# A change to a kernel

A Trainium2 kernel in Tile. Each change is traced through the code before it is run; then its result is given, and at the end why.

## The inputs

From the reference program:

~~~python
D_MODEL = 1024
BATCH = 1
SEQ = 512
DEPTH = 1
DEC_BATCH = 8
DEC_SEQ = 8
PAST_LEN = 4096
PAGE_SIZE = 128
P_DIM = 256
H_A = 4
DH_A = 64
E_A = 2 * DH_A
H_R = 4
K_R = 128
V_R = 128
HGRN_CHUNK = 32
Q_BLOCK = 128
N_GROUPS = 4
EXPERTS_PER_GROUP = 4
N_EXPERTS = N_GROUPS * EXPERTS_PER_GROUP
TOP_K = 2
D_EXPERT = 256
ROPE_THETA = 10000.0
EPS = 1e-6
NEG_INF = -1e30
ATT_WIDTH = H_A * E_A
REC_WIDTH = H_R * V_R
IN_WIDTHS = (2 * H_A * DH_A, 2 * H_A * DH_A, H_A * E_A, H_R * K_R, H_R * K_R, H_R * V_R, H_R * V_R, D_MODEL, D_MODEL)
D_IN = sum(IN_WIDTHS)
kernel_name = 'diffattn_hgrn2_hmoe_hybrid_step'
~~~

The reference program's inputs, by name, type and shape:

~~~text
x_prompt: float32 [1, 512, 1024]
x_sample: float32 [8, 8, 1024]
p_prompt: float32 [1, 1, 512, 256]
p_sample: float32 [1, 8, 8, 256]
cache_k: float32 [1, 320, 128, 4, 2, 64]
cache_v: float32 [1, 320, 128, 4, 128]
state_hgrn: float32 [1, 8, 4, 128, 128]
page_table: int32 [8, 32]
g_mix: float32 [1, 1024]
w_in: float32 [1, 1024, 5632]
lam: float32 [1, 4, 64]
g_subln: float32 [1, 128]
lb_param: float32 [2, 512]
g_rec: float32 [1, 128]
w_branch_a: float32 [1, 512, 1024]
w_branch_r: float32 [1, 512, 1024]
w_out: float32 [1, 1024, 1024]
g_ffn: float32 [1, 1024]
w_route_group: float32 [1, 1024, 4]
b_route_group: float32 [1, 4]
w_route_expert: float32 [1, 1024, 16]
b_route_expert: float32 [1, 16]
w_exp_gate: float32 [1, 16, 1024, 256]
w_exp_up: float32 [1, 16, 1024, 256]
w_exp_down: float32 [1, 16, 256, 1024]
g_ple: float32 [1, 1024]
w_ple_gate: float32 [1, 1024, 1024]
w_ple: float32 [1, 256, 1024]
g_final: float32 [1024]
~~~

## The kernel

This version passes the check below. Parts that the changes do not touch are left out, as marked.

~~~python
from collections import defaultdict
from contextlib import ExitStack
import numpy as np
import concourse.bass as bass
import concourse.tile as tile
from concourse import mybir
F32 = mybir.dt.float32
F32R = mybir.dt.float32r
BF = mybir.dt.bfloat16
I32 = mybir.dt.int32
AF = mybir.ActivationFunctionType
ALU = mybir.AluOpType
AX = mybir.AxisListType
PSUM = bass.MemoryType.PSUM
D = 1024
SEQ = 512
NB = 8
T = 8
NT = SEQ + NB * T
HALF = NT // 2
PAST = 4096
PAGE = 128
NPG = PAST // PAGE
H = 4
DH = 64
E = 128
C = 32
EPS = 1e-6
NEG = -1e30
NE = 16
DE = 256
MAXOV = 8
NTL = NE + MAXOV
ISD = 0.125
LAM_INIT = 0.2
TOK = [(0, 128), (128, 128), (256, 128), (384, 128), (512, 64)]
def _consts():
    p = np.arange(128)
    c = {}
    pos = np.concatenate([np.arange(SEQ), np.tile(PAST + np.arange(T), NB)]).astype(np.float32)
# ... lines 41 to 43 left out
    c["sin"] = np.sin(ang) * np.where(p % 64 < 32, -1.0, 1.0)[:, None]
    c["ident"] = np.eye(128)
    c["causal"] = np.where(p[None, :] <= p[:, None], 0.0, NEG)
    s, t = p[:, None], p[None, :]
# ... lines 48 to 59 left out
    hh, low, tt = p // 32, p % 32 < 16, (p % 32) // 2
    c["emat"] = np.concatenate([np.arange(4)[:, None] == hh[None, :], np.zeros((124, 128))], 0)
    c["esel"] = (np.arange(4)[None, :] == hh[:, None]) & low[:, None]
    ht = np.arange(32)
# ... lines 64 to 75 left out
        c[f"rep{dh}"] = m
    return {k: np.asarray(v, np.float32) for k, v in c.items()}
CONST = _consts()
CA = ["cos", "sin"]
CR = ["rep0", "rep1"]
CC = ["upper", "lane128", "iota128"]
CB = [k for k in CONST if k not in CA + CR + CC]
COFF = {}
for _grp in (CA, CR, CC, CB):
    _o = 0
    for _k in _grp:
        COFF[_k] = (_o, CONST[_k].shape[1])
        _o += CONST[_k].shape[1]
ORDER = [("kv", h) for h in range(4)] + [("r", h) for h in range(4)]
def _in_cols():
    base = {"q": 0, "k": 512, "v": 1024, "qr": 1536, "fr": 2048, "ir": 2560, "gr": 3072, "ga": 3584, "gg": 4608}
    order = [("q", h) for h in range(4)]
    for x in ORDER:
        order += [("k", x[1]), ("v", x[1])] if x[0] == "kv" else [(w, x[1]) for w in ("fr", "qr", "ir", "gr")]
    order += [("gg", m) for m in range(8)] + [("ga", m) for m in range(8)]
    return order, [base[w] + j * 128 for w, j in order]
IN_ORDER, IN_COLS = _in_cols()
IN_AT = {x: i for i, x in enumerate(IN_ORDER)}
CHUNKS = [("in", i) for i in range(44)] + [("br", i) for i in range(8)] + [("out", i) for i in range(8)]
CH_AT = {x: i for i, x in enumerate(CHUNKS)}
SM = {}
_o = 0
for _k, _n in (("g_mix", 8), ("g_subln", 1), ("g_rec", 1), ("lb", 8), ("g_ffn", 8)):
    SM[_k] = (_o, _n)
    _o += _n
NSM = _o
def wkey(tl):
    return ("e", tl) if tl < NE else ("f", tl - NE)
def _morder():
    r = []
    for tl in range(NE):
        r += [wkey(tl) + (0,), wkey(tl) + (1,)] + ([wkey(tl - 1) + (2,)] if tl else [])
        if tl == 4:
            r.append(("pl",))
    return r + [wkey(NE - 1) + (2,)] + [wkey(NE) + (c,) for c in range(3)] + [("pg", c) for c in range(4)]
MORDER = _morder()
class Event:
    def __init__(self):
        self.t = None
class Lane:
    def __init__(self, gen, prio, t=0.0):
        self.gen, self.prio, self.t, self.wait, self.done, self.eng = gen, prio, t, None, Event(), None
def _free(ap):
    return int(np.prod(ap.shape[1:]))
class Engine:
    def __init__(self, k, eng, cost):
        self.k, self.eng, self.cost, self.clk = k, eng, cost, 0.0
    def __getattr__(self, name):
        f = getattr(self.eng, name)
        def g(*a, **kw):
            lane = self.k.lane
            if "dma" in name:
                out = kw.get("out", a[0] if a else None)
                d = self.k.dma
                d.clk = max(d.clk, lane.t, self.k.pe.clk) + int(np.prod(out.shape)) * 4 / 350e3
                lane.t, lane.eng = d.clk + 2.0, None
            else:
                hop = 0.0 if lane.eng is None else (0.0 if self is self.k.pe else 0.06) if lane.eng is self else 0.2
                self.clk = max(self.clk, lane.t + hop) + self.cost(name, a, kw)
                lane.t, lane.eng = self.clk, self
            return f(*a, **kw)
        return g
def _cost_pe(name, a, kw):
    out, lhs, rhs = a[0], a[1], a[2]
    if name == "transpose":
        return 0.109
    m, n = _free(lhs), _free(rhs)
    if rhs.dtype == F32R:
        return 0.212 if m > 64 and n <= 128 else n / 2400 + 0.003
    if rhs.dtype == F32:
        if m <= 32:
            return max(0.066, n / 2050)
        return n / 600 + 0.004 if n >= 128 or m <= 64 else 0.425
    return max(n / 2400, 0.03)
def _cost_dve(name, a, kw):
    n = _free(kw.get("in_", a[1]) if name.startswith("reduce") or name == "tensor_reduce" else a[0])
    return 0.07 + n * (0.00104 if name not in ("reciprocal", "tensor_tensor_scan") else 0.0021)
def _cost_act(name, a, kw):
    return 0.05 + _free(a[0]) * 0.00088 + (0.2 if "accum_out" in kw else 0.0)
class NC:
    pass
class Kern:
    def __init__(self, tc, a, o):
# ... lines 164 to 166 left out
        nc = self.nc = NC()
        nc.raw = r
        self.dma = Engine(self, None, None)
        nc.tensor = self.pe = Engine(self, r.tensor, _cost_pe)
# ... lines 171 to 174 left out
        self.lanes, self.lane = [], None
        self.cap, self.used = {}, {}
        self.sure, self.held = {"qkv": 2, "attn": 5, "hgrn": 3}, 0
    def spawn(self, gen, prio):
        l = Lane(gen, prio, self.lane.t if self.lane else 0.0)
        self.lanes.append(l)
        return l.done
    def run_lanes(self, until=None):
        while self.lanes if until is None else any(e.t is None for e in until):
            ok = [l for l in self.lanes if self.can(l)]
            if not ok:
                raise RuntimeError(f"lanes stuck: {[(l.gen.__name__, l.wait) for l in self.lanes]} {self.used}")
            now = [l for l in ok if l.t <= self.pe.clk]
            if now:
                l = min(now, key=lambda x: x.prio)
            else:
                l = min(ok, key=lambda x: x.t)
                self.pe.clk = l.t
            self.lane = l
# ... lines 194 to 200 left out
    def can(self, l):
        w = l.wait
        if w is None:
            return True
        if isinstance(w, Event):
            if w.t is None:
                return False
            l.t = max(l.t, w.t)
            l.wait = None
            return True
        return self.used[w[0]] + (w[1]() if callable(w[1]) else w[1]) <= self.cap[w[0]]
    def set(self, ev):
        ev.t = self.lane.t
    def free(self, tag, n=1):
        self.used[tag] -= n
        assert self.used[tag] >= 0
    def take(self, tag):
        self.used[tag] += 1
        assert self.used[tag] <= self.cap[tag], tag
    def pool(self, st, name, tags, **kw):
        p = st.enter_context(self.tc.tile_pool(name=name, bufs=1, **kw))
        for k, v in tags.items():
            self.cap[k], self.used[k] = v, 0
            self.pools[k] = p
    def tl(self, tag, shape, dt=F32):
        self.n += 1
        self.take(tag)
        return self.pools[tag].tile(list(shape), dt, name=f"{tag}_{self.n}", tag=tag, bufs=self.cap[tag])
    def f(self, dt=F32, w=NT):
        return self.tl("F", [128, w], dt)
    def t(self, pool, shape, dt=F32, tag=None):
        self.n += 1
        return pool.tile(list(shape), dt, name=f"{tag}_{self.n}", tag=tag)
    def small(self, shape, dt=F32, tag="sm"):
        self.n += 1
        w = int(np.prod(shape[1:]))
        return self.pS.tile(list(shape), dt, name=f"{tag}_{self.n}", tag=f"{tag}{w}", bufs=8 if tag == "sm" and w <= 16 else 4 if tag == "oh" else 1 if tag in ("al", "w", "wx", "d") else 2)
    def cb(self, k):
        o, n = COFF[k]
        return (self.constc if k in CC else self.constb)[:, o:o + n]
    def aside(self, f):
        t, eng = self.lane.t, self.lane.eng
        f()
        e, self.lane.t, self.lane.eng = self.lane.t + 0.2, t, eng
        return e
    def split(self, hi, lo, src):
        self.nc.scalar.copy(hi, src)
        self.nc.vector.tensor_tensor(lo, src, hi.bitcast(F32), op=ALU.subtract)
    def rsqrt(self, x, shape):
        nc = self.nc
        ti = self.small(shape, I32, "ni")
        y = self.small(shape, F32, "ny")
        tm = self.small(shape, F32, "nt")
        nc.vector.tensor_scalar(ti, x.bitcast(I32), 1, None, op0=ALU.logical_shift_right)
        nc.vector.tensor_scalar(y.bitcast(I32), ti, -1, 0x5F3759DF, op0=ALU.mult, op1=ALU.add)
        for _ in range(3):
            nc.vector.tensor_tensor(tm, x, y, op=ALU.mult)
            nc.vector.scalar_tensor_tensor(tm, tm, -0.5, y, op0=ALU.mult, op1=ALU.mult)
            nc.vector.scalar_tensor_tensor(y, tm, 1.5, y, op0=ALU.add, op1=ALU.mult)
        return y
    def rstd(self, ss, n, shape):
        x = self.small(shape, F32, "nx")
        self.nc.vector.tensor_scalar(x, ss, 1.0 / n, EPS, op0=ALU.mult, op1=ALU.add)
        return self.rsqrt(x, shape)
# ... lines 265 to 287 left out
        scr = self.small([128, DH])
# ... lines 289 to 301 left out
        lb = self.smalls[:, SM["lb"][0]:SM["lb"][0] + 8].rearrange("p (a h) -> p a h", a=2)
# ... lines 303 to 319 left out
        nc.vector.tensor_scalar(hg, self.smalls[:, SM["g_rec"][0]:SM["g_rec"][0] + 1], 0.5, None, op0=ALU.mult)
# ... lines 321 to 324 left out
        self.smalls = self.t(self.pK, [128, NSM], F32, "smalls")
# ... lines 326 to 344 left out
        self.lane.t = 0.0
        pss = self.tl("aux", [128, 8])
        def square(k):
            nc.scalar.activation(xr[k], xr[k], AF.Square)
        def add(k):
            nc.vector.tensor_tensor(xr[k - 1], xr[k - 1], xr[k], op=ALU.add)
# ... lines 351 to 356 left out
            def parts():
                nc.scalar.activation(h, xr[k], AF.Copy, scale=g)
                if k:
                    self.aside(lambda: square(k - 1))
                nc.vector.scalar_tensor_tensor(l, xr[k], g, h.bitcast(F32), op0=ALU.mult, op1=ALU.subtract)
                self.set(self.xev[k])
                if k and k % 2 == 0:
                    self.aside(lambda: add(k - 1))
# ... lines 365 to 367 left out
        self.lane.t = e
# ... lines 369 to 387 left out
            nc.vector.tensor_scalar(dg, self.cb("ident"), r[:, i:i + 1], None, op0=ALU.mult)
# ... lines 389 to 398 left out
    def lane_setup(self):
        yield self.cbev
        self.setup_pages()
        self.set(self.kvgo)
        yield self.rbev
        yield from self.setup_rest()
        self.set(self.setev)
    def issue_w(self, j):
        i, c = j // 2, slice(j % 2 * 512, j % 2 * 512 + 512)
        raw = self.tl("raw", [128, 512])
        src = self.a["w_" + CHUNKS[i][0]][CHUNKS[i][1]]
        e = self.aside(lambda: self.nc.sync.dma_start(raw, src[:, c]))
        self.wraw.append(raw)
        self.wrev[j].t = e
    def lane_wdma(self):
        nc = self.nc
        yield self.go
        for j in range(2, 120):
            yield ("raw", 1)
            self.issue_w(j)
            if j == 3:
                self.cosT, self.sinT = self.f(), self.f()
                nc.gpsimd.dma_start(self.cosT, self.a["consta"][:, 0])
                nc.gpsimd.dma_start(self.sinT, self.a["consta"][:, 1])
# ... lines 423 to 443 left out
        sl = [slice(0, HALF), slice(HALF, NT)]
        c = CH_AT["in", i]
        yield self.wev[2 * c]
        hi, lo = (x.rearrange("p (k c) -> p k c", k=8) for x in self.wsp[c])
# ... lines 448 to 479 left out
    def lane_late(self, i, z, a, b):
        yield self.rbev
        self.nc.vector.tensor_tensor(z[:, a:b], z[:, a:b], self.rb[:, a:b], op=ALU.mult)
        self.set(self.zev[i])
    def lane_main(self):
        for i in range(44):
            yield from self.in_proj(i)
        self.free("H", 8)
        yield from self.branches()
        yield from self.out_proj()
    def to_tok(self, z, tok, tail):
        nc = self.nc
        ident = self.cb("ident")
        yield ("aux", 2)
        p1, p2 = self.tl("aux", (128, 4, 128)), self.tl("aux", (128, 128))
        for i in range(4):
            nc.tensor.transpose(p1[:, i], z[:, i * 128:(i + 1) * 128], ident)
        nc.tensor.transpose(p2[:64], z[:, 512:], ident)
        nc.scalar.copy(tok, p1)
        nc.vector.tensor_copy(tail, p2[:64])
        self.free("aux", 2)
    def rope(self, x, c0, c1, sh):
        nc = self.nc
        rot = self.rot[:, :_free(x)]
        rv = rot if sh is None else rot.rearrange("p (h n) -> p h n", h=sh)
        tab = lambda t: t[:, c0:c1] if sh is None else t[:, None, c0:c1].to_broadcast([128, sh, c1 - c0])
        for i in range(4):
            j = i ^ 1
            nc.scalar.copy(rv[32 * i:32 * i + 32], x[32 * j:32 * j + 32])
        nc.vector.tensor_tensor(x, x, tab(self.cosT), op=ALU.mult)
        nc.vector.tensor_tensor(rv, rv, tab(self.sinT), op=ALU.mult)
        nc.vector.tensor_tensor(x, x, rv, op=ALU.add)
# ... lines 512 to 594 left out
    def lane_mid(self, waits, st):
# ... lines 596 to 600 left out
        self.pT = self.ctx.enter_context(self.tc.tile_pool(name="pT", bufs=1, side="right"))
# ... lines 602 to 638 left out
        nc.scalar.activation(s, s, AF.Exp, scale=ISD)
# ... lines 640 to 647 left out
        nc.tensor.transpose(pt, s, self.cb("ident"))
# ... lines 649 to 700 left out
            nc.tensor.matmul(pm, m1, self.cb("ident"), start=True, stop=True)
# ... lines 702 to 708 left out
            nc.tensor.matmul(pb, mb, self.cb("ident")[:4, :4], start=True, stop=True)
# ... lines 710 to 757 left out
    def lane_batches(self):
        yield self.newev
        yield self.setev
        for b in range(NB):
            yield self.accev[b]
            yield self.stev[4 * b + 3]
            yield from self.finish_batch(b)
            self.set(self.finev[b])
# ... lines 766 to 768 left out
        on = self.small([128, 128])
# ... lines 770 to 777 left out
        sm, sl = self.statm[:, b % 2], self.statl[:, b % 2]
# ... lines 779 to 784 left out
        nc.scalar.activation(al, al, AF.Exp, scale=ISD)
        yield
        w = self.small([4, 5, 16], F32, "w")
        nc.vector.tensor_tensor(w, al, sl, op=ALU.mult)
# ... lines 789 to 822 left out
            nc.tensor.transpose(p, yo, self.cb("ident"))
# ... lines 824 to 829 left out
    def hgrn_setup(self):
        nc = self.nc
        self.at = [self.t(self.pR, [128, 128], F32, f"at{i}") for i in range(2)]
        self.at8 = self.t(self.pR, [64, 64], F32, "at8")
        self.qem = self.t(self.pR, [128, NB, 32], F32, "qem")
        self.d1 = self.t(self.pR, [128, NT], F32, "d1")
        for x in (*self.at, self.at8, self.qem, self.d1):
            nc.gpsimd.memset(x, 0.0)
    def split_y(self, b, h):
        yield ("Hy", 1)
        hl = self.tl("Hy", [128, 2, NT], F32R)
        y = self.y[b, h]
        if b:
            self.split(hl[:, 0], hl[:, 1], y)
        else:
            self.split(hl[:, 0, :SEQ], hl[:, 1, :SEQ], y[:, :SEQ])
            self.split(hl[:, 0, SEQ:], hl[:, 1, SEQ:], self.yas[:, h])
        self.free("F")
        self.ysp[b, h] = hl
        self.set(self.yev[b, h])
    def branches(self):
        nc = self.nc
        sl = [slice(0, HALF), slice(HALF, NT)]
        self.mg = []
        for b in (1, 0):
            for m in range(8):
                i = CH_AT["br", (1 - b) * 4 + m // 2]
                yield self.wev[2 * i + 1]
                hi, lo = (x.rearrange("p (m k c) -> p m k c", m=2, k=4)[:, m % 2] for x in self.wsp[i])
                gr = self.z[28 + m]
                g = gr if b else self.z[36 + m]
                for n in range(2):
                    yield ("in", 1)
                    ps = self.tl("in", [128, 512])
                    for k in range(4):
                        yield self.yev[b, k]
                        yh, yl = self.ysp[b, k][:, 0], self.ysp[b, k][:, 1]
                        nc.tensor.matmul(ps[:, :HALF], hi[:, k], yh[:, sl[n]], start=k == 0, stop=False)
                        nc.tensor.matmul(ps[:, :HALF], hi[:, k], yl[:, sl[n]], start=False, stop=False)
                        nc.tensor.matmul(ps[:, :HALF], lo[:, k], yh[:, sl[n]], start=False, stop=k == 3)
                    self.aside(lambda: nc.vector.scalar_tensor_tensor(g[:, sl[n]], g[:, sl[n]], 1.0, ps[:, :HALF], op0=ALU.add, op1=ALU.mult))
                    self.free("in")
                if m % 2:
                    self.free("hi")
                    self.free("lo")
                if b == 0:
                    yield ("F", 2)
                    h, l = self.f(F32R), self.f(F32R)
                    def merge():
                        nc.vector.tensor_tensor(g, g, gr, op=ALU.add)
                        nc.scalar.activation(h, g, AF.Copy, scale=0.5)
                        nc.vector.scalar_tensor_tensor(l, g, 0.5, h.bitcast(F32), op0=ALU.mult, op1=ALU.subtract)
                    e = self.aside(merge)
                    self.free("F", 2)
                    self.mg.append((h, l))
            self.free("Hy", 4)
        self.lane.t = e
    def rows_setup(self):
        nc, a = self.nc, self.a
        W = self.tt
# ... lines 890 to 894 left out
        nc.gpsimd.dma_start(self.constc, a["constc"])
        g0 = SM["g_ffn"][0]
        nc.vector.tensor_tensor(wr, wr, self.smalls[:, g0:g0 + 8, None].to_broadcast([128, 8, 32]), op=ALU.mult)
        cbf = W("cbf", 2, 128, dt=BF)
        nc.vector.tensor_copy(cbf[:, 0], self.cb("upper"))
# ... lines 900 to 908 left out
        nc.vector.memset(self.lg[64:, 4], 0.0)
    def grow_load(self, i):
        g = self.tl("H", [128, D])
        e = self.aside(lambda: self.nc.sync.dma_start(g, self.a["grows"][i:i + 1, :].to_broadcast([128, D])))
        self.grow[i] = g
        return e
    def out_proj(self):
# ... lines 916 to 921 left out
        yield ("H", 1)
        self.grow_load(0)
        self.rows_setup()
        for j in range(2):
# ... lines 926 to 941 left out
            self.free("Hy", 6)
            self.free("hi")
            self.free("lo")
        self.free("F", 16)
    def lane_route(self, i):
# ... lines 947 to 949 left out
        for j in range(2):
# ... lines 951 to 954 left out
            hT.append(self.f(w=512))
            self.aside(lambda: nc.scalar.activation(hT[j][:n], xs, AF.Square, accum_out=self.ssq[:n, i, j:j + 1]))
            yield ("aux", 1)
            p = self.tl("aux", (128, 4, 128))
            for k in range(4):
                nc.tensor.transpose(p[:, k, :n], xs[:, k * 128:k * 128 + 128], self.cb("ident")[:n, :n])
            nc.scalar.copy(hT[j].rearrange("p (k t) -> p k t", k=4)[:, :, :n], p[:, :, :n])
            self.free("aux")
        t = self.lane.t
        ss = self.small([128, 1], F32, "ssr")[:n]
        nc.vector.tensor_tensor(ss, self.ssq[:n, i, 0:1], self.ssq[:n, i, 1:2], op=ALU.add)
        r = self.rstd(ss, D, [n, 1])
        t, self.lane.t = self.lane.t, t
        yield ("aux", 1)
        pl = self.tl("aux", (128, 32))
        for k in range(8):
            nc.tensor.matmul(pl[:n], hT[k // 4][:, (k % 4) * 128:(k % 4) * 128 + n], self.wr[:, k], start=k == 0, stop=k == 7)
        self.lane.t = max(self.lane.t, t)
        yield
        nc.vector.scalar_tensor_tensor(self.lg[:n, i], pl[:n], r, self.brow[:n], op0=ALU.mult, op1=ALU.add)
        self.free("aux")
        self.free("F", 2)
        self.set(self.lgev[i])
        yield ("H", 1)
        hf = self.tl("H", [128, D])
        def end():
            nc.vector.scalar_tensor_tensor(hf[:n], x1[:n], r, self.grow[0][:n], op0=ALU.mult, op1=ALU.mult)
            nc.sync.dma_start(self.hf_d[t0:t0 + n, :], hf[:n])
        self.aside(end)
        self.free("H")
        self.routed += 1
        if self.routed == 5:
            self.free("H")
    def lane_mdma(self):
        a = self.a
        yield self.midev
        for key in MORDER[:-4]:
            if key == ("pl",):
                yield from self.mload(key, a["w_pl"].rearrange("p k n -> p (k n)"))
            elif key[0] == "e":
                _, e, c = key
                yield from self.mload(key, a["w_gu"][e, c] if c < 2 else a["w_dn"][e])
            elif key[2] == 0:
                yield self.ovev
                yield from self.lane_further(0)
        for c in range(4):
            yield from self.mload(("pg", c), a["w_pg"][c])
    def lane_msplit(self, keys):
        for key in keys:
            yield self.mrev[key + (0,)]
            yield ("mw", 2)
            hi, lo = self.tl("mw", [128, 2048], F32R), self.tl("mw", [128, 2048], F32R)
            for c in range(2):
                yield self.mrev[key + (c,)]
                sl = slice(c * 1024, c * 1024 + 1024)
                self.split(hi[:, sl], lo[:, sl], self.mraw[key + (c,)])
                self.free("mr")
            self.mw[key] = (hi, lo)
            self.set(self.mwev[key])
    def lane_mx(self, tiles):
        nc = self.nc
        yield self.slev
        for tl in tiles:
            if tl == NE:
                yield self.slev2
            yield ("X", 1)
            x = self.tl("X", [128, D])
            nc.gpsimd.indirect_dma_start(out=x, out_offset=None, in_=self.hf_d,
                                         in_offset=bass.IndirectOffsetOnAxis(ap=self.slots[:, tl:tl + 1], axis=0))
            self.xg[tl] = x
            self.set(self.xgev[tl])
            self.lane.t -= 1.5
    def lane_mt(self, tiles):
        nc = self.nc
        for tl in tiles:
            yield self.xgev[tl]
            yield ("xs", 1)
            x = self.xg[tl]
            xs = self.tl("xs", [128, 2, 8, 128], F32R)
            for g in range(2):
                yield ("tp", 1)
                p = self.tl("tp", (128, 4, 128))
                for k in range(4):
                    c0 = (4 * g + k) * 128
                    nc.tensor.transpose(p[:, k], x[:, c0:c0 + 128], self.cb("ident"))
                self.split(xs[:, 0, 4 * g:4 * g + 4], xs[:, 1, 4 * g:4 * g + 4], p)
                self.free("tp")
            self.free("X")
            self.xs[tl] = xs
            self.set(self.xsev[tl])
    def lane_gu(self, tiles):
        nc = self.nc
        for tl in tiles:
# ... lines 1048 to 1066 left out
            def act():
                nc.scalar.activation(hid[:, 0], ps[:, :DE], AF.Tanh, scale=0.5)
                nc.vector.scalar_tensor_tensor(hid[:, 0], hid[:, 0], 1.0, ps[:, :DE], op0=ALU.add, op1=ALU.mult)
                nc.vector.scalar_tensor_tensor(hid[:, 1], hid[:, 0], 0.5, ps[:, DE:], op0=ALU.mult, op1=ALU.mult)
# ... lines 1071 to 1074 left out
    def lane_dn(self, tiles):
        nc = self.nc
        for tl in tiles:
# ... lines 1078 to 1082 left out
            for k in range(2):
                nc.tensor.transpose(p[:, k], hid[:, k * 128:k * 128 + 128], self.cb("ident"))
            yield ("hs", 1)
            hs = self.tl("hs", [128, 2, 2, 128], F32R)
            self.split(hs[:, 0], hs[:, 1], p)
            self.free("tp")
            self.free("hd")
# ... lines 1090 to 1092 left out
            for c in range(2):
                yield ("dn", 1)
                ps = self.tl("dn", [128, 512])
                for k in range(2):
# ... lines 1097 to 1099 left out
                    nc.tensor.matmul(ps, hs[:, 1, k], wh, start=False, stop=k == 1)
                t = self.aside(lambda: (nc.scalar.copy if c else nc.vector.tensor_copy)(y[:, c * 512:c * 512 + 512], ps))
                self.free("dn")
            self.free("mw", 2)
# ... lines 1104 to 1108 left out
        self.lane.t = t
    def moe_lanes(self, tiles, x=True):
        if x:
            self.spawn(self.lane_mx(tiles), 1)
        self.spawn(self.lane_mt(tiles), 2)
        self.spawn(self.lane_gu(tiles), 4)
        return self.spawn(self.lane_dn(tiles), 3)
    def lane_further(self, j):
        a = self.a
        e = self.nc.raw.values_load(self.ovx[0:1, j:j + 1], engines=[mybir.EngineType.SP], min_val=0, max_val=NE - 1)
        for c in range(3):
            src = a["w_gu"][bass.ds(e, 1), c] if c < 2 else a["w_dn"][bass.ds(e, 1)]
            yield from self.mload(("f", j, c), src.rearrange("o p n -> (o p) n"))
    def lane_ple_input(self):
        nc, a = self.nc, self.a
        yield ("H", 3)
        rp = self.tl("H", [128, 2, NT])
        hi, lo = self.tl("H", [128, 2, NT], F32R), self.tl("H", [128, 2, NT], F32R)
        nc.sync.dma_start(rp, a["pT"])
        yield
        self.split(hi, lo, rp)
        yield self.mwev[("pl",)]
        ws = [x.rearrange("p (k n) -> p k n", k=2) for x in self.mw[("pl",)]]
        for i, (t0, n) in enumerate(TOK):
            o = self.tl("po", [128, D])
            for j in range(2):
                yield ("dn", 1)
                ps = self.tl("dn", [128, 512])
                sl = slice(j * 512, j * 512 + 512)
                for k in range(2):
                    nc.tensor.matmul(ps[:n], hi[:, k, t0:t0 + n], ws[0][:, k, sl], start=k == 0, stop=False)
                    nc.tensor.matmul(ps[:n], hi[:, k, t0:t0 + n], ws[1][:, k, sl], start=False, stop=False)
                    nc.tensor.matmul(ps[:n], lo[:, k, t0:t0 + n], ws[0][:, k, sl], start=False, stop=k == 1)
                self.aside(lambda: nc.scalar.copy(o[:n, sl], ps[:n]))
                self.free("dn")
            self.pw.append(o)
        self.free("H", 3)
        self.free("mw", 2)
    def lane_finish(self, i):
        nc = self.nc
        t0, n = TOK[i]
        x, pw = self.x1[i], self.pw[i]
        ys = []
        yield ("R", 2)
        for c in range(2):
            y = self.tl("R", [128, D])
            nc.gpsimd.indirect_dma_start(out=y[:n], out_offset=None, in_=self.y_d,
                                         in_offset=bass.IndirectOffsetOnAxis(ap=self.rows[:n, c * 5 + i:c * 5 + i + 1], axis=0))
            self.lane.t -= 1.5
            ys.append(y)
        self.lane.t += 1.5
        yield
        for c in range(2):
            nc.vector.scalar_tensor_tensor(x[:n], ys[c][:n], self.wt[:n, i, c:c + 1], x[:n], op0=ALU.mult, op1=ALU.add)
        hp = ys[0]
        ss = self.small([128, 1])[:n]
        nc.scalar.activation(ys[1][:n], x[:n], AF.Square, accum_out=ss)
        self.free("R")
        yield
        r = self.rstd(ss, D, [n, 1])
        nc.vector.scalar_tensor_tensor(hp[:n], x[:n], r, self.grow[1][:n], op0=ALU.mult, op1=ALU.mult)
        yield ("xs", 1)
        xs = self.tl("xs", [128, 2, 8, 128], F32R)
        for g in range(2):
            yield ("tp", 1)
            p = self.tl("tp", (128, 4, 128))
            for k in range(4):
                c0 = (4 * g + k) * 128
                nc.tensor.transpose(p[:, k, :n], hp[:n, c0:c0 + 128], self.cb("ident")[:n, :n])
            self.split(xs[:, 0, 4 * g:4 * g + 4, :n], xs[:, 1, 4 * g:4 * g + 4, :n], p[:, :, :n])
            self.free("tp")
        th = ys[0]
        s2 = self.small([128, 2], F32, "s2")[:n]
        e = 0.0
        for j in range(2):
            yield ("gu", 1)
            ps = self.tl("gu", [128, 512])
            for k in range(8):
                if k % 2 == 0:
                    yield self.mwev["pg", k // 2]
                wh, wl = (w[:, (k % 2) * 1024 + j * 512:(k % 2) * 1024 + j * 512 + 512] for w in self.mw["pg", k // 2])
                nc.tensor.matmul(ps[:n], xs[:, 0, k, :n], wh, start=k == 0, stop=False)
                nc.tensor.matmul(ps[:n], xs[:, 0, k, :n], wl, start=False, stop=False)
                nc.tensor.matmul(ps[:n], xs[:, 1, k, :n], wh, start=False, stop=k == 7)
            sl = slice(j * 512, j * 512 + 512)
            def act():
                nc.scalar.activation(th[:n, sl], ps[:n], AF.Tanh, scale=0.5)
                nc.vector.scalar_tensor_tensor(th[:n, sl], th[:n, sl], 1.0, pw[:n, sl], op0=ALU.add, op1=ALU.mult)
                nc.vector.scalar_tensor_tensor(x[:n, sl], th[:n, sl], 0.5, x[:n, sl], op0=ALU.mult, op1=ALU.add)
                nc.scalar.activation(th[:n, sl], x[:n, sl], AF.Square, accum_out=s2[:, j:j + 1])
            e = self.aside(act)
            self.free("gu")
        self.free("xs")
        self.lane.t = e
        yield
        nc.vector.tensor_tensor(s2[:, 0:1], s2[:, 0:1], s2[:, 1:2], op=ALU.add)
        r = self.rstd(s2[:, 0:1], D, [n, 1])
        nc.vector.scalar_tensor_tensor(th[:n], x[:n], r, self.grow[2][:n], op0=ALU.mult, op1=ALU.mult)
        self.aside(lambda: nc.sync.dma_start(self.o["y"][t0:t0 + n, :], th[:n]))
        self.free("R")
    def run(self):
        tc, nc = self.tc, self.nc
        EV = lambda n: [Event() for _ in range(n)]
        self.pools = {}
        self.go, self.kvgo, self.rbev, self.qev, self.newev, self.slev, self.slev2, self.ovev, self.kvend = EV(9)
        self.xev, self.wrev, self.wev, self.zev, self.kev, self.vev = EV(8), EV(120), EV(120), EV(44), EV(32), EV(32)
        self.xev1, self.hev, self.accev, self.finev, self.ptev, self.stev = EV(10), EV(4), EV(NB), EV(NB), EV(4 * NB), EV(4 * NB)
        self.cbev, self.midev, self.setev = EV(3)
        self.lgev = EV(5)
        self.pev, self.pc, self.hpev, self.hp, self.y = EV(16), [], EV(4), {}, {}
        self.wraw, self.wsp, self.z, self.ks, self.vs_ = [], [], {}, [], []
        self.yev, self.ysp = {(b, h): Event() for b in range(2) for h in range(4)}, {}
        self.grow, self.x1, self.routed = {}, [], 0
        self.mrev, self.mwev = defaultdict(Event), defaultdict(Event)
        self.mraw, self.mw, self.xg, self.xs, self.hid, self.pw = {}, {}, {}, {}, {}, []
        self.xgev, self.xsev, self.hidev = EV(NTL), EV(NTL), EV(NTL)
        with ExitStack() as ctx:
            self.ctx = ctx
            ctx.enter_context(tc.manual_schedule())
            one = lambda st, name, **k: st.enter_context(tc.tile_pool(name=name, bufs=1, **k))
            self.pK, self.pS = one(ctx, "pK"), one(ctx, "pS")
            dram = one(ctx, "dr", space=bass.MemoryType.DRAM)
            self.hf_d = dram.tile([NT, D], F32, name="hf_d")
            self.y_d = dram.tile([NTL * 128, D], F32, name="y_d")
            self.pool(ctx, "pH", {"H": 8}, side="right")
            with ExitStack() as c1:
                self.c1 = c1
                self.pool(c1, "psA", {"in": 2, "sc": 1, "acc": 1, "ms": 1, "aux": 3}, space=PSUM)
                self.pJ = one(c1, "pJ")
                self.pool(c1, "pA", {"F": 23, "raw": 3, "hi": 2, "lo": 2})
                ck = ExitStack()
                self.pR, self.pQ = one(ck, "pR"), one(ck, "pQ")
# ... lines 1241 to 1247 left out
                for k, (g, w) in enumerate(lanes):
                    e = self.spawn(g, k)
                    alls.append(e)
                    if w:
                        ends.append(e)
                alls.append(self.spawn(self.lane_mid(ends, ck), 8))
                self.spawn(self.lane_mdma(), 0)
                self.run_lanes(alls)
            with ExitStack() as c2:
# ... lines 1257 to 1259 left out
                tiles = list(range(NE + 1))
                self.spawn(self.lane_mx(tiles), 1)
                self.run_lanes(self.xgev[:2])
                self.further()
                self.pool(c2, "pM", {"mw": 8, "xs": 2, "po": 5})
                c3 = ExitStack()
                self.pool(c3, "pN", {"hd": 2, "hs": 2, "Yo": 2})
                self.spawn(self.lane_msplit(MORDER), 0)
                moe = self.moe_lanes(tiles, False)
                ple = self.spawn(self.lane_ple_input(), 5)
                self.spawn(self.lane_tail([ple, moe], c3), 0)
                self.run_lanes()
    def more(self, n, who=None):
        return ("F", lambda: n + sum(v for k, v in self.sure.items() if k != who))
    def lane_pv(self):
        nc = self.nc
        for h in range(4):
            ss = self.small([128, 4], F32, "pss")
            for qb in range(4):
                yield self.pev[4 * h + qb]
# ... lines 1280 to 1288 left out
                for kb in range(qb + 1):
                    nc.tensor.transpose(pt[:, kb], p[:, kb * 128:kb * 128 + 128], self.cb("ident"))
                self.used["p0"] -= 1
                nc.scalar.copy(pts[:, :n], pt[:, :qb + 1].rearrange("p k t -> p (k t)"))
# ... lines 1293 to 1298 left out
                def end():
                    scr = self.small([128, 128])
                    nc.scalar.copy(y[:, qb * 128:qb * 128 + 128], po)
                    nc.scalar.activation(scr, y[:, qb * 128:qb * 128 + 128], AF.Square, accum_out=ss[:, qb:qb + 1])
                if qb < 3:
                    self.aside(end)
                else:
                    end()
                self.free("aux")
# ... lines 1308 to 1310 left out
            yield
            r = self.rstd(ss, E, [128, 4])
            for qb in range(4):
                nc.vector.tensor_scalar(y[:, qb * 128:qb * 128 + 128], y[:, qb * 128:qb * 128 + 128], r[:, qb:qb + 1], 1.0 - LAM_INIT, op0=ALU.mult, op1=ALU.mult)
            yield ("aux", 1)
            pt = self.tl("aux", [128, 512])
            for qb in range(4):
                nc.tensor.transpose(pt[:, qb * 128:qb * 128 + 128], y[:, qb * 128:qb * 128 + 128], self.cb("ident"))
            self.aside(lambda: nc.vector.tensor_scalar(y[:, :SEQ], pt, self.gsub, None, op0=ALU.mult))
            self.free("aux")
            self.y[0, h] = y
    def lane_hprep(self):
# ... lines 1323 to 1325 left out
        fc = self.fc
        chunks = ((slice(0, SEQ), C, SEQ // C), (slice(SEQ, NT), T, NB))
        for h in range(4):
            i0 = IN_AT["fr", h]
# ... lines 1330 to 1335 left out
            f, kk, w1 = self.f(), self.f(), self.f()
            nc.scalar.activation(z, z, AF.Tanh, scale=0.5)
            nc.vector.tensor_scalar(f, z, col(1), col(0), op0=ALU.mult, op1=ALU.add)
            nc.vector.tensor_scalar(kk, z, col(2), col(3), op0=ALU.mult, op1=ALU.add)
# ... lines 1340 to 1370 left out
    def lane_hblocks(self):
        nc = self.nc
        for h in range(4):
# ... lines 1374 to 1470 left out
            for i in range(4):
                nc.tensor.transpose(p1[:, i * 128:i * 128 + 128], y[:, i * 128:i * 128 + 128], self.cb("ident"))
            nc.tensor.transpose(p2, ys[:64], self.cb("ident")[:64, :64])
            def end():
                nc.vector.scalar_tensor_tensor(z[:, :SEQ], p1, self.hgrec, z[:, :SEQ], op0=ALU.mult, op1=ALU.mult)
                nc.vector.scalar_tensor_tensor(z[:, SEQ:], p2, self.hgrec, z[:, SEQ:], op0=ALU.mult, op1=ALU.mult)
# ... lines 1477 to 1480 left out
            self.held -= 1
            if self.held == 0 and h < 3:
                self.sure["hgrn"] = 3
    def tt(self, tag, *shape, dt=F32):
        return self.t(self.pT, [128, *shape], dt, tag)
    def lane_dispatch(self):
        nc, W = self.nc, self.tt
        V = nc.vector
# ... lines 1489 to 1493 left out
        def argmax(v, oh, tag):
            m, eq, ix = W(tag, 5), W("eq", 5, 4), W("ix", 5)
            V.reduce_max(m, v, axis=AX.X)
            V.tensor_tensor(eq, v, bc(m[:, :, None], 5, 4), op=ALU.is_ge)
            V.scalar_tensor_tensor(eq, eq, -64.0, bc(self.io64[:, None, :], 5, 4), op0=ALU.mult, op1=ALU.add)
            V.tensor_reduce(ix, eq, axis=AX.X, op=ALU.min)
            V.tensor_tensor(oh, bc(io16[:, None, :4], 5, 4), bc(ix[:, :, None], 5, 4), op=ALU.is_equal)
            return m
# ... lines 1502 to 1522 left out
        R, r = W("R", 2, 5, 16), W("r", 10)
        V.tensor_tensor(R, oh, bc(pr[:, None], 2, 5, 16), op=ALU.mult)
        self.free("aux")
        V.reduce_sum(r, R.rearrange("p c i e -> p (c i) e"), axis=AX.X)
        s4, q, rr, q0 = W("s4", 10, 4), W("q", 10), W("rr", 10), W("q0", 10)
        V.tensor_tensor(s4, bc(self.thr[:, None, :], 10, 4), bc(r[:, :, None], 10, 4), op=ALU.is_le)
        V.reduce_sum(q, s4, axis=AX.X)
        V.scalar_tensor_tensor(rr, q, -128.0, r, op0=ALU.mult, op1=ALU.add)
        V.tensor_scalar(q0, q, 0.0, None, op0=ALU.is_equal)
        ohf = oh.rearrange("p c i e -> p (c i) e")
        ohq, rhs, am = W("ohq", 10, 16), W("rhs", 10, 2, 16, dt=BF), W("am", 10, 128, dt=BF)
        lane, tidx = self.cb("lane128"), self.tidx.rearrange("p c i -> p (c i)")
# ... lines 1535 to 1542 left out
        self.slots = self.t(self.pK, [128, NTL], I32, "slots")
        lo = W("lo", 16)
        V.tensor_copy(lo, pi[:, 0:16])
        V.scalar_tensor_tensor(self.slots[:, 0:16], pi[:, 16:32], 128.0, lo, op0=ALU.mult, op1=ALU.add)
        self.free("aux")
        self.set(self.slev)
# ... lines 1549 to 1559 left out
        V.tensor_tensor_scan(inc, z16, nov, 0.0, op0=ALU.mult, op1=ALU.add)
        V.tensor_tensor(ovb, inc, nov, op=ALU.subtract)
        ge, lt = W("ge", MAXOV, 16), W("lt", MAXOV, 16)
        io8 = bc(io16[:, :MAXOV, None], MAXOV, 16)
# ... lines 1564 to 1593 left out
        V.reduce_sum(ex, R.rearrange("p c i e -> p (c i) e"), axis=AX.X)
        V.scalar_tensor_tensor(x, ex, 16.0, o, op0=ALU.subtract, op1=ALU.subtract)
        V.tensor_tensor(x, x, q0, op=ALU.mult)
        V.tensor_tensor(x, x, o, op=ALU.add)
        V.tensor_scalar(x, x, 16.0, 128.0, op0=ALU.add, op1=ALU.mult)
        self.rows = self.t(self.pK, [128, 10], I32, "rows")
        V.tensor_tensor(self.rows, x, rr, op=ALU.add)
        eg, se, d, wt = W("eg", 5, 4), W("se", 5), W("d", 5), self.t(self.pK, [128, 5, 2], F32, "wt")
        V.tensor_tensor(eg, lg[:, :, 0:4], bc(gm[:, :, None], 5, 4), op=ALU.subtract)
        V.tensor_tensor(d, v2, v1, op=ALU.subtract)
        nc.scalar.activation(eg, eg, AF.Exp)
        nc.scalar.activation(d, d, AF.Exp)
        yield
        V.reduce_sum(se, eg, axis=AX.X)
        V.scalar_tensor_tensor(se, d, 1.0, se, op0=ALU.add, op1=ALU.mult)
        V.reciprocal(wt[:, :, 0], se)
        V.tensor_tensor(wt[:, :, 1], wt[:, :, 0], d, op=ALU.mult)
        self.wt = wt
    def mload(self, key, src):
        for c in range(2):
            yield ("mr", 1)
            raw = self.tl("mr", [128, 1024])
            t = self.aside(lambda: self.nc.sync.dma_start(raw, src[:, c * 1024:c * 1024 + 1024]))
            self.mraw[key + (c,)] = raw
            self.mrev[key + (c,)].t = t
    def lane_tail(self, moe, st):
        yield moe[0]
        for i in (1, 2):
            yield ("H", 1)
            self.grow_load(i)
        yield moe[1]
        st.close()
        self.pool(self.c2, "pE", {"R": 4})
        for i in range(5):
            self.spawn(self.lane_finish(i), 1 + i)
    def further(self):
        nc, tc = self.nc, self.tc
        keep = self.lanes, dict(self.cap), dict(self.used), dict(self.pools)
        self.lanes = []
        with ExitStack() as st:
            self.pool(st, "pO", {"mr": 6, "mw": 6, "X": 1, "xs": 1, "hd": 1, "hs": 1, "Yo": 1})
            nov = nc.raw.values_load(self.ovx[0:1, MAXOV:MAXOV + 1], min_val=0, max_val=MAXOV)
            with ExitStack() as si:
                for j in range(1, MAXOV):
                    si.enter_context(tc.If(nov > j))
                    self.spawn(self.lane_further(j), 0)
                    self.spawn(self.lane_msplit([("f", j, c) for c in range(3)]), 0)
                    self.moe_lanes([NE + j])
                    self.run_lanes()
        self.lanes, self.cap, self.used, self.pools = keep
def host(inputs):
    x = {k: np.asarray(v) for k, v in inputs.items()}
    f = lambda v: np.ascontiguousarray(v)
    part = lambda w: f(w.reshape(-1, 128, w.shape[-1]).transpose(1, 0, 2))
    r = {}
    xt = np.concatenate([x["x_prompt"].reshape(SEQ, D), x["x_sample"].reshape(NB * T, D)], 0)
    r["xtok"] = f(xt)
    r["xT"] = part(xt.T)
    p = np.concatenate([x["p_prompt"].reshape(SEQ, -1), x["p_sample"].reshape(NB * T, -1)], 0)
    r["pT"] = part(p.T)
    w = x["w_in"][0].reshape(8, 128, -1)
    r["w_in"] = f(np.stack([w[:, :, c:c + 128].transpose(1, 0, 2).reshape(128, 1024) for c in IN_COLS]))
    kc = x["cache_k"][0].reshape(-1, 32, 4, H, 2, 2, 32)
    r["kc"] = f(kc.transpose(0, 4, 6, 5, 3, 2, 1).reshape(-1, 1024))
    r["vc"] = f(x["cache_v"][0].reshape(-1, 2048))
    r["page_table"] = f(x["page_table"])
    r["state"] = f(x["state_hgrn"][0].transpose(2, 1, 0, 3))
    r["lam"] = f(x["lam"][0])
    lb = x["lb_param"].reshape(2, 4, 128).transpose(2, 0, 1).reshape(128, 8)
    r["smalls"] = f(np.concatenate([x["g_mix"][0].reshape(8, 128).T, x["g_subln"][0][:, None], x["g_rec"][0][:, None], lb, x["g_ffn"][0].reshape(8, 128).T], 1))
    r["grows"] = f(np.stack([x["g_ffn"][0], x["g_ple"][0], x["g_final"]]))
    r["b_r"] = f(np.concatenate([x["b_route_group"][0], x["b_route_expert"][0], np.zeros(12, np.float32)]))
    wr = np.concatenate([x["w_route_group"][0], x["w_route_expert"][0], np.zeros((D, 12), np.float32)], 1)
    r["w_r"] = part(wr)
    wb = np.stack([x["w_branch_r"][0], x["w_branch_a"][0]]).reshape(2, 4, 128, 4, 2, 128)
    r["w_br"] = f(wb.transpose(0, 3, 2, 4, 1, 5).reshape(8, 128, 1024))
    wo = x["w_out"][0].reshape(4, 2, 128, 2, 512)
    r["w_out"] = f(wo.transpose(3, 0, 2, 1, 4).reshape(8, 128, 1024))
    gu = np.concatenate([x["w_exp_gate"][0], x["w_exp_up"][0]], -1)
    r["w_gu"] = f(gu.reshape(NE, 2, 4, 128, 512).transpose(0, 1, 3, 2, 4).reshape(NE, 2, 128, 2048))
    r["w_dn"] = f(x["w_exp_down"][0].reshape(NE, 2, 128, D).transpose(0, 2, 1, 3).reshape(NE, 128, 2048))
    r["w_pg"] = f(x["w_ple_gate"][0].reshape(4, 2, 128, D).transpose(0, 2, 1, 3).reshape(4, 128, 2048))
    r["w_pl"] = part(x["w_ple"][0])
    r["consta"] = f(np.stack([CONST[k] for k in CA], 1))
    r["constr"] = f(np.concatenate([CONST[k] for k in CR], 1))
    r["constc"] = f(np.concatenate([CONST[k] for k in CC], 1))
    r["constb"] = f(np.concatenate([CONST[k] for k in CB], 1))
    return r
OUTS = {"y": (NT, D), "k": (NT, 512), "v": (NT, 512), "sp": (128, 4, 128), "ss": (128, 4, NB, 128)}
def unpack(r):
    s = lambda v: np.ascontiguousarray(v)
    return (s(r["y"][:SEQ].reshape(1, SEQ, D)), s(r["y"][SEQ:].reshape(NB, T, D)),
            s(r["k"][:SEQ].reshape(1, 1, SEQ, H, 2, DH)), s(r["v"][:SEQ].reshape(1, 1, SEQ, H, E)),
            s(r["sp"].transpose(1, 0, 2)[None, None]),
            s(r["k"][SEQ:].reshape(1, NB, T, H, 2, DH)), s(r["v"][SEQ:].reshape(1, NB, T, H, E)),
            s(r["ss"].transpose(2, 1, 0, 3)[None]))
def kernel(**inputs):
    import concourse.bacc as _bacc
    from concourse.bass_utils import run_bass_kernel_spmd as _run
    arrays = host(inputs)
    nc = _bacc.Bacc("TRN2", target_bir_lowering=False, num_devices=1)
    a = {k: nc.dram_tensor(f"in_{k}", v.shape, mybir.dt.from_np(v.dtype), kind="ExternalInput").ap() for k, v in arrays.items()}
    o = {k: nc.dram_tensor(f"out_{k}", v, F32, kind="ExternalOutput").ap() for k, v in OUTS.items()}
    with tile.TileContext(nc) as tc:
        Kern(tc, a, o).run()
    r = _run(nc, [{f"in_{k}": v for k, v in arrays.items()}], core_ids=[0]).results[0]
    return unpack({k: r[f"out_{k}"] for k in OUTS})
~~~

## The check

Each version is built for the chip and then run in the instruction-level simulator with its race detector on. The run must end, and the outputs must be finite and agree with the reference within bounds. A version can fail by a data race, a semaphore race, a deadlock, NaN or inf, wrong values, a read of memory that it has not written, or a refusal by the build. The simulator fills memory that was never written with NaN and refuses most reads of bytes that still belong to an earlier tile. Tile gives a tile its slot at its first write; tiles of one tag take their slots in the order in which the code first writes them, while other ready work may be reordered; a deadlock over slots is found when the kernel is built. The race detector takes semaphore waits and drains, with what follows from them, as order. Queue order serves between TensorE's matmuls and transposes, except in the row-tile case below; on another engine it does not order a compute instruction's write after an earlier compute instruction's read, whatever the distance. It also counts as data races, when nothing orders them, two engines on one PSUM bank and 32-partition quadrant, reads included; two matmuls from different row tiles of one tiling mode into one bank and quadrant; and two Pool instructions in which different Q7 cores both read or both write the same 16 partitions, the cores being counted from each operand's start partition. A wait on an engine's compute instruction covers its earlier compute instructions. Most reads of SBUF or PSUM bytes last written under another tensor's name are refused, padding included.

## Change 1, to the kernel above

~~~diff
--- before.py
+++ after.py
@@ -100,7 +100,7 @@
 CH_AT = {x: i for i, x in enumerate(CHUNKS)}
 SM = {}
 _o = 0
-for _k, _n in (("g_mix", 8), ("g_subln", 1), ("g_rec", 1), ("lb", 8), ("g_ffn", 8)):
+for _k, _n in (("g_mix", 8), ("g_subln", 1), ("g_rec", 1), ("lb", 8), ("g_ffn", 8), ("g_ple", 8)):
     SM[_k] = (_o, _n)
     _o += _n
 NSM = _o
@@ -1000,6 +1000,7 @@
         for c in range(4):
             yield from self.mload(("pg", c), a["w_pg"][c])
     def lane_msplit(self, keys):
+        nc = self.nc
         for key in keys:
             yield self.mrev[key + (0,)]
             yield ("mw", 2)
@@ -1007,7 +1008,13 @@
             for c in range(2):
                 yield self.mrev[key + (c,)]
                 sl = slice(c * 1024, c * 1024 + 1024)
-                self.split(hi[:, sl], lo[:, sl], self.mraw[key + (c,)])
+                raw = self.mraw[key + (c,)]
+                if key[0] == "pg":
+                    g = self.smalls[:, SM["g_ple"][0] + 2 * key[1] + c:][:, 0:1]
+                    nc.scalar.activation(hi[:, sl], raw, AF.Copy, scale=g)
+                    nc.vector.scalar_tensor_tensor(lo[:, sl], raw, g, hi[:, sl].bitcast(F32), op0=ALU.mult, op1=ALU.subtract)
+                else:
+                    self.split(hi[:, sl], lo[:, sl], raw)
                 self.free("mr")
             self.mw[key] = (hi, lo)
             self.set(self.mwev[key])
@@ -1144,68 +1151,70 @@
             self.pw.append(o)
         self.free("H", 3)
         self.free("mw", 2)
-    def lane_finish(self, i):
+    def lane_finish(self, i, tag):
         nc = self.nc
         t0, n = TOK[i]
         x, pw = self.x1[i], self.pw[i]
         ys = []
-        yield ("R", 2)
+        yield (tag, 2)
         for c in range(2):
-            y = self.tl("R", [128, D])
+            y = self.tl(tag, [128, D])
             nc.gpsimd.indirect_dma_start(out=y[:n], out_offset=None, in_=self.y_d,
                                          in_offset=bass.IndirectOffsetOnAxis(ap=self.rows[:n, c * 5 + i:c * 5 + i + 1], axis=0))
             self.lane.t -= 1.5
             ys.append(y)
         self.lane.t += 1.5
-        yield
-        for c in range(2):
-            nc.vector.scalar_tensor_tensor(x[:n], ys[c][:n], self.wt[:n, i, c:c + 1], x[:n], op0=ALU.mult, op1=ALU.add)
-        hp = ys[0]
-        ss = self.small([128, 1])[:n]
-        nc.scalar.activation(ys[1][:n], x[:n], AF.Square, accum_out=ss)
-        self.free("R")
-        yield
-        r = self.rstd(ss, D, [n, 1])
-        nc.vector.scalar_tensor_tensor(hp[:n], x[:n], r, self.grow[1][:n], op0=ALU.mult, op1=ALU.mult)
         yield ("xs", 1)
         xs = self.tl("xs", [128, 2, 8, 128], F32R)
+        th, scr = ys
+        ss = self.small([128, 4], F32, f"s4{i}_")[:n]
         for g in range(2):
+            sl = slice(g * 512, g * 512 + 512)
+            for c in range(2):
+                nc.vector.scalar_tensor_tensor(x[:n, sl], ys[c][:n, sl], self.wt[:n, i, c:c + 1], x[:n, sl], op0=ALU.mult, op1=ALU.add)
+            self.aside(lambda: nc.scalar.activation(scr[:n, sl], x[:n, sl], AF.Square, accum_out=ss[:, g:g + 1]))
             yield ("tp", 1)
             p = self.tl("tp", (128, 4, 128))
             for k in range(4):
                 c0 = (4 * g + k) * 128
-                nc.tensor.transpose(p[:, k, :n], hp[:n, c0:c0 + 128], self.cb("ident")[:n, :n])
+                nc.tensor.transpose(p[:, k, :n], x[:n, c0:c0 + 128], self.cb("ident")[:n, :n])
             self.split(xs[:, 0, 4 * g:4 * g + 4, :n], xs[:, 1, 4 * g:4 * g + 4, :n], p[:, :, :n])
             self.free("tp")
-        th = ys[0]
-        s2 = self.small([128, 2], F32, "s2")[:n]
-        e = 0.0
+        self.free(tag)
+        def rstd():
+            nc.vector.tensor_tensor(ss[:, 0:1], ss[:, 0:1], ss[:, 1:2], op=ALU.add)
+            r = self.rstd(ss[:, 0:1], D, [n, 1])
+            nc.vector.tensor_scalar(ss[:, 1:2], r, 0.5, None, op0=ALU.mult)
+        er = None
         for j in range(2):
             yield ("gu", 1)
             ps = self.tl("gu", [128, 512])
             for k in range(8):
                 if k % 2 == 0:
                     yield self.mwev["pg", k // 2]
+                if k == 4 and j == 0:
+                    er = self.aside(rstd)
                 wh, wl = (w[:, (k % 2) * 1024 + j * 512:(k % 2) * 1024 + j * 512 + 512] for w in self.mw["pg", k // 2])
                 nc.tensor.matmul(ps[:n], xs[:, 0, k, :n], wh, start=k == 0, stop=False)
                 nc.tensor.matmul(ps[:n], xs[:, 0, k, :n], wl, start=False, stop=False)
                 nc.tensor.matmul(ps[:n], xs[:, 1, k, :n], wh, start=False, stop=k == 7)
             sl = slice(j * 512, j * 512 + 512)
             def act():
-                nc.scalar.activation(th[:n, sl], ps[:n], AF.Tanh, scale=0.5)
+                nc.scalar.activation(th[:n, sl], ps[:n], AF.Tanh, scale=ss[:, 1:2])
                 nc.vector.scalar_tensor_tensor(th[:n, sl], th[:n, sl], 1.0, pw[:n, sl], op0=ALU.add, op1=ALU.mult)
                 nc.vector.scalar_tensor_tensor(x[:n, sl], th[:n, sl], 0.5, x[:n, sl], op0=ALU.mult, op1=ALU.add)
-                nc.scalar.activation(th[:n, sl], x[:n, sl], AF.Square, accum_out=s2[:, j:j + 1])
+                nc.scalar.activation(th[:n, sl], x[:n, sl], AF.Square, accum_out=ss[:, 2 + j:3 + j])
+            self.lane.t = max(self.lane.t, er)
             e = self.aside(act)
             self.free("gu")
         self.free("xs")
         self.lane.t = e
         yield
-        nc.vector.tensor_tensor(s2[:, 0:1], s2[:, 0:1], s2[:, 1:2], op=ALU.add)
-        r = self.rstd(s2[:, 0:1], D, [n, 1])
-        nc.vector.scalar_tensor_tensor(th[:n], x[:n], r, self.grow[2][:n], op0=ALU.mult, op1=ALU.mult)
+        nc.vector.tensor_tensor(ss[:, 2:3], ss[:, 2:3], ss[:, 3:4], op=ALU.add)
+        r = self.rstd(ss[:, 2:3], D, [n, 1])
+        nc.vector.scalar_tensor_tensor(th[:n], x[:n], r, self.grow[1][:n], op0=ALU.mult, op1=ALU.mult)
         self.aside(lambda: nc.sync.dma_start(self.o["y"][t0:t0 + n, :], th[:n]))
-        self.free("R")
+        self.free(tag)
     def run(self):
         tc, nc = self.tc, self.nc
         EV = lambda n: [Event() for _ in range(n)]
@@ -1618,14 +1627,13 @@
             self.mrev[key + (c,)].t = t
     def lane_tail(self, moe, st):
         yield moe[0]
-        for i in (1, 2):
-            yield ("H", 1)
-            self.grow_load(i)
+        yield ("H", 1)
+        self.grow_load(1)
         yield moe[1]
         st.close()
         self.pool(self.c2, "pE", {"R": 4})
         for i in range(5):
-            self.spawn(self.lane_finish(i), 1 + i)
+            self.spawn(self.lane_finish(i, "mr" if i < 3 else "R"), 1 + i)
     def further(self):
         nc, tc = self.nc, self.tc
         keep = self.lanes, dict(self.cap), dict(self.used), dict(self.pools)
@@ -1660,8 +1668,8 @@
     r["state"] = f(x["state_hgrn"][0].transpose(2, 1, 0, 3))
     r["lam"] = f(x["lam"][0])
     lb = x["lb_param"].reshape(2, 4, 128).transpose(2, 0, 1).reshape(128, 8)
-    r["smalls"] = f(np.concatenate([x["g_mix"][0].reshape(8, 128).T, x["g_subln"][0][:, None], x["g_rec"][0][:, None], lb, x["g_ffn"][0].reshape(8, 128).T], 1))
-    r["grows"] = f(np.stack([x["g_ffn"][0], x["g_ple"][0], x["g_final"]]))
+    r["smalls"] = f(np.concatenate([x["g_mix"][0].reshape(8, 128).T, x["g_subln"][0][:, None], x["g_rec"][0][:, None], lb, x["g_ffn"][0].reshape(8, 128).T, x["g_ple"][0].reshape(8, 128).T], 1))
+    r["grows"] = f(np.stack([x["g_ffn"][0], x["g_final"]]))
     r["b_r"] = f(np.concatenate([x["b_route_group"][0], x["b_route_expert"][0], np.zeros(12, np.float32)]))
     wr = np.concatenate([x["w_route_group"][0], x["w_route_expert"][0], np.zeros((D, 12), np.float32)], 1)
     r["w_r"] = part(wr)
~~~

### Trace

1. Hunks in order.
- `SM` gains `("g_ple", 8)`: offsets g_mix 0, g_subln 8, g_rec 9, lb 10, g_ffn 18, g_ple 26; `NSM` goes from 26 to 34.
- `lane_msplit`: for "pg" keys, `split` is replaced by a scaled copy on ScalarE and a `scalar_tensor_tensor` on VectorE, both with a column of `smalls` as pointer scalar.
- `lane_finish(i, tag)`: the gather tiles come from `tag`; the combine is done per 512 columns; `x` is transposed unnormalised; `ss` is a [128, 4] tile of tag `s4{i}_4`; the row factor moves into the Tanh scale; `grow[2]` becomes `grow[1]`.
- `lane_tail`: one `grow_load(1)`; tag "mr" for i < 3, "R" for i = 3, 4.
- `host`: `smalls` gains 8 columns; `grows` drops `g_ple`.

2. Is the gain column the right one? `w_pg` is `reshape(4, 2, 128, D).transpose(0, 2, 1, 3)`, so chunk `key[1]`, half c, partition p holds weight row (2·key[1] + c)·128 + p. `g_ple.reshape(8, 128).T` puts `g_ple[k*128 + p]` at partition p, column 26 + k. The slice starts at `26 + 2*key[1] + c`: (0,0) gives 26, (1,1) gives 29, (3,1) gives 33, the last column of 34. In `lane_finish`, k reads `mw["pg", k // 2]` at `(k % 2) * 1024`, the same k. Rows and gains agree. The host order of the concatenation matches `SM`. The load of `smalls` is left out; the tile is `[128, NSM]` and the DRAM shape comes from the host array, both 34 wide.

3. Are the new split operands legal? `scale=g` is a [128, 1] fp32 SBUF pointer, which the Trainium skill, "ScalarE: Activation LUTs", allows for scale and bias. `raw`, `g` and `hi` all start at partition 0, so the VectorE instruction has its inputs in one quadrant. `lo = raw*g - hi` is the remainder of the scaled value, so hi + lo = raw·g. `hi[:, sl]` is written before it is read, in one tile, and `self.free("mr")` still follows both reads.

4. Algebra. Old: tanh(0.5·((x·r·g) @ W)). New: tanh((0.5·r)·(x @ (g·W))). `ps[:n]` has tokens on partitions, since the stationary operand is `xs[:, 0, k, :n]`; `ss[:, 1:2]` has tokens on partitions too, n = 128 or 64 rows. The factor r is per token, so it commutes out of the product. `grows` row 1 is now `g_final`, loaded by `grow_load(1)` into `self.grow[1]`, which the last multiply reads; `grow[0]` stays `g_ffn`.

5. Columns of `ss`. g = 0 writes column 0 and g = 1 column 1 through `accum_out`. `rstd()` is traced at j = 0, k = 4, after both: column 0 becomes the sum, then column 1 becomes 0.5·r. The add reads column 1 before the overwrite; Tile tracks that edge on the tile. `act` at j = 0 follows the k loop, so the scale and `er` exist; `max(self.lane.t, er)` never meets None. `act` writes columns 2 and 3, and the final add reads them afterwards. No column is read unwritten. Each i has its own tag, so five live `ss` tiles never compete. Growth is five small tags of two slots and 32 bytes of `smalls`, against the dropped `s2` tag; the total cannot be formed from the printed lines.

6. Order of `x`, `th`, `scr`. For g = 0 both combines read `ys[0]`, `ys[1]` at columns 0:512, then Square overwrites `scr = ys[1]` there; g = 1 uses columns 512:1024, still holding gathered data. The transposes of g read columns (4g + k)·128, that is 0..511 and 512..1023, each after its combine. `act` rewrites `x[:n, sl]` only after both transpose groups, and `th = ys[0]` is first overwritten in `act`, after all combines. ScalarE and TensorE both read `x`, which is SBUF. PSUM use of "tp" and "gu" is unchanged in shape and readers.

7. Is "mr" a live pool with room at the tail? The line creating the outer "mr" pool is left out. `lane_mdma` is spawned under `c1` but is not in `alls`, and its "pg" loads feed `lane_msplit(MORDER)` under `c2`, so the pool outlives `c1`; `lane_mid` opens a right-side pool on `self.ctx`. `further` restores `self.pools`. `st.close()` closes only `c3` (hd, hs, Yo). `mload` tiles are [128, 1024] fp32, equal to [128, D], and `tl` passes the same `bufs`. The cap is not printed; `yield (tag, 2)` needs at least 2.

8. Can lanes stick on "mr" against the "pg" loads? "mw" has 8 slots. When the tail spawns, the 17 tiles and the ple lane have freed theirs, and the four "pg" keys need exactly 4·2 = 8. `lane_mdma` and `lane_msplit` have priority 0, below finish lanes 1 to 3, but they may be time-blocked. Worst case: the "pg" loads are partly outstanding. Six "mw" slots are held by tile 16 until `lane_gu` and `lane_dn` free them, so later "pg" splits fall late. Their raws are loaded ahead as far as the cap allows, and each split frees a slot that `lane_mdma` refills. A finish lane holds 2 slots, drops to 1 after the transposes with no "pg" event needed, provided it gets "xs". If lanes 0 and 1 get "xs" (cap 2), each releases one slot, so at least one "mr" slot returns to the loads even if lane 2 holds two. Lane 2 may take the two freed slots before `lane_mdma`, only if a load is pending and time-blocked; a pending load with a free slot has an old lane time and priority 0, so it runs first. A stick looks unlikely.

9. Slot cycles. "xs" is now taken before the combine, while two `tag` tiles are held. A lane with "xs" needs "tp", "gu", "pg" weights; none depends on a lane waiting for "xs". Priority by i holds among ready lanes, and any holder finishes and frees "xs". Frees: `self.free(tag)` after the g loop comes after the last Square on `scr`; the second follows the output DMA of `th`. Two takes, two frees. Every `free` follows the tracing of the tile's last use, so a new tile's first write is traced after a release.

10. Shared `rstd` scratch. Tags nx1, ni1, ny1, nt1 have 2 slots. Both calls consume `r` with no `yield` between creation and last read: `rstd()` copies it into `ss[:, 1:2]`, and the final call multiplies at once. Interleaved lanes cannot hold more than one set.

11. Weighing. No printed line shows a fault. The riskiest new access is the gather into "mr" tiles after the weight loads; it is closed by `yield (tag, 2)` and the `self.free("mr")` after the split reads. Remaining risks are a slot stick from step 8 and SBUF space, both resting on unprinted caps. The version is expected to pass.

Verdict before the run: it passes the check (chance of passing: 77 in 100).

### Result

The version passed the check.

## Why change 1 passed

A near version deadlocked:

~~~text
DeadlockException: Deadlock detected!
Tile s4_2294_12917 (needed by I-12920, InstActivation from kernel.py::141) is waiting for a slot of tag 's44' of pool 'pS' (bufs=2); all of that tag's slots are held by s4_2277_12790, s4_2282_12809.
If the tiles on a line above must be live at the same time, raise bufs= for their tag or give some of them another tag.
  line 1705, in kernel: with tile.TileContext(nc) as tc:
~~~

From that version to this one:

~~~diff
--- before.py
+++ after.py
@@ -1168,5 +1168,5 @@
         xs = self.tl("xs", [128, 2, 8, 128], F32R)
         th, scr = ys
-        ss = self.small([128, 4], F32, "s4")[:n]
+        ss = self.small([128, 4], F32, f"s4{i}_")[:n]
         for g in range(2):
             sl = slice(g * 512, g * 512 + 512)
~~~

The weakest place is the lifetime of `ss` in `lane_finish`. The change merges the two shorter-lived statistics tiles, `ss` and `s2`, into one [128, 4] tile. It is first written by the Square in the g loop and last read by the final `rstd`, after `self.free("xs")`. `small` does not call `take`, so the lanes' cap counting never holds a lane back for it; only Tile's slots limit it.

For the tag "s4" with w = 4, `small` builds the tag `s44` with `bufs` 2, shared by all five lanes. "xs" has 2 slots and is freed before the closing `yield`, so a third lane can take "xs" and write its `ss` while two earlier ones are still live. The near version's message shows this: `s4_2294_12917`, needed by the activation I-12920 (likely a lane's first Square), waits for tag `s44` while `s4_2277_12790` and `s4_2282_12809` hold both slots. The holders' last reads are likely traced behind it. Tile found this while building, so no program was produced.

The line `ss = self.small([128, 4], F32, f"s4{i}_")[:n]` gives each of the five lanes its own tag, `s40_4` to `s44_4`, with one tile each. The rule comes from the message: tiles live together need enough `bufs` or separate tags. The count comes from the code. A chip run: not run.

The trace in hindsight. Step 5 decided it: "Each i has its own tag, so five live `ss` tiles never compete." It closed the real risk in one line, without noting that `small` bypasses the lane caps. Steps 7 and 8 rested on left-out lines: where the "mr" pool is opened, its cap, and the claim that six "mw" slots are held by tile 16. Step 2 rested on the unprinted load of `smalls`. The pass settles these doubts for this build and simulator run: "mr" is live with room, the lanes do not stick, the space fits, and the values agree.

To carry over. When a change lengthens a small tile's life across yields in a lane that is spawned several times, count how many copies are live at once against the `bufs` its tag gets, especially where the allocator does not go through the lanes' cap counting.
